# A change to a kernel

A Trainium2 kernel in Tile. Each change is traced through the code before it is run; then its result is given, and at the end why.

## The inputs

From the reference program:

~~~python
D_MODEL = 1024
BATCH = 1
SEQ = 512
DEPTH = 1
CTX_LEN = 256
GRID_W = 64
N_HEADS = 8
HEAD_DIM = 64
V_DIM = 2 * HEAD_DIM
QK_WIDTH = N_HEADS * 2 * HEAD_DIM
ATTN_WIDTH = N_HEADS * V_DIM
POOL_WINDOWS = (2, 4, 8, 16)
POOL_GROUPS = len(POOL_WINDOWS)
POOL_GROUP_DIM = 128
POOL_WIDTH = POOL_GROUPS * POOL_GROUP_DIM
N_BRANCH = 2
D_FF = 2816
ROPE_BASE = 10000.0
ROPE_AXIS_DIM = HEAD_DIM // 2
Q_BLOCK = 128
N_MOD = 9
EPS = 1e-6
Q_OFF = 0
K_OFF = Q_OFF + QK_WIDTH
V_OFF = K_OFF + QK_WIDTH
P_OFF = V_OFF + ATTN_WIDTH
G_OFF = P_OFF + POOL_WIDTH
IN_COLS = G_OFF + N_BRANCH * D_MODEL
kernel_name = "hybrid_diffattn_pool_macaron_dit"
_drawn_inputs = setup_inputs
def setup_inputs(seed: int = 0) -> dict:
    key = jax.random.key(seed)
    ks = jax.random.split(key, 21)
    def nrm(k, shape, s):
        return jax.random.normal(k, shape, jnp.float32) * s
    return {
        "x": nrm(ks[0], (BATCH, SEQ, D_MODEL), 1.0),
        "c": nrm(ks[1], (BATCH, D_MODEL), 1.0),
        "ctx": nrm(ks[2], (BATCH, CTX_LEN, D_MODEL), 1.0),
        "c_ctx": nrm(ks[3], (D_MODEL,), 1.0),
        "w_mod": nrm(ks[4], (DEPTH, D_MODEL, N_MOD * D_MODEL), 0.5 * D_MODEL ** -0.5),
        "b_mod": nrm(ks[5], (DEPTH, N_MOD * D_MODEL), 0.01),
        "g_norm": 1.0 + nrm(ks[6], (DEPTH, 3, D_MODEL), 0.02),
        "w_ffn_gu": nrm(ks[7], (DEPTH, 2, D_MODEL, 2 * D_FF), D_MODEL ** -0.5),
        "w_ffn_down": nrm(ks[8], (DEPTH, 2, D_FF, D_MODEL), D_FF ** -0.5),
        "w_in": nrm(ks[9], (DEPTH, D_MODEL, IN_COLS), D_MODEL ** -0.5),
        "lambda_q1": nrm(ks[10], (DEPTH, HEAD_DIM), 0.1),
        "lambda_k1": nrm(ks[11], (DEPTH, HEAD_DIM), 0.1),
        "lambda_q2": nrm(ks[12], (DEPTH, HEAD_DIM), 0.1),
        "lambda_k2": nrm(ks[13], (DEPTH, HEAD_DIM), 0.1),
        "g_subln": 1.0 + nrm(ks[14], (DEPTH, V_DIM), 0.02),
        "w_pool": nrm(ks[15], (DEPTH, POOL_GROUPS, POOL_GROUP_DIM, POOL_GROUP_DIM), POOL_GROUP_DIM ** -0.5),
        "pool_scale": 1.0 + nrm(ks[16], (DEPTH, POOL_WIDTH), 0.02),
        "w_branch_attn": nrm(ks[17], (DEPTH, ATTN_WIDTH, D_MODEL), ATTN_WIDTH ** -0.5),
        "w_branch_pool": nrm(ks[18], (DEPTH, POOL_WIDTH, D_MODEL), POOL_WIDTH ** -0.5),
        "w_out": nrm(ks[19], (DEPTH, D_MODEL, D_MODEL), D_MODEL ** -0.5),
        "g_final": 1.0 + nrm(ks[20], (D_MODEL,), 0.02),
    }
def setup_inputs(seed=0):
    import zlib
    import numpy as np
    out = dict(_drawn_inputs(seed))
    spreads = {}
    factors = {'b_mod': 5.408,
     'g_norm': 8.0,
     'lambda_q1': 200.0,
     'lambda_k1': 2.924,
     'lambda_q2': 50.704,
     'lambda_k2': 26.168,
     'g_subln': 200.0,
     'pool_scale': 69.341,
     'g_final': 27.467}
    for name, (base, spread) in spreads.items():
        noise = np.random.default_rng([zlib.crc32(name.encode()), seed]).standard_normal(out[name].shape)
        drawn = base * np.exp(spread * noise) if base else spread * noise
        out[name] = jnp.asarray(drawn.astype(out[name].dtype))
    for name, factor in factors.items():
        out[name] = (out[name] * factor).astype(out[name].dtype)
    return out
~~~

## The kernel

This version passes the check below.

~~~python
from collections import deque
from contextlib import ExitStack
import numpy as np
import concourse.bass as bass
import concourse.tile as tile
from concourse import mybir
from concourse._compat import with_exitstack
F32 = mybir.dt.float32
F32R = mybir.dt.float32r
AF = mybir.ActivationFunctionType
ALU = mybir.AluOpType
AX = mybir.AxisListType
PSUM = bass.MemoryType.PSUM
P = 128
D = 1024
KT = D // P
SEQ = 512
CTX = 256
KEYS = SEQ + CTX
FF = 2816
NJ = FF // P
HEADS = 8
WINDOWS = (2, 4, 8, 16)
GRID_W = 64
EPS = 1e-6
OUT_SCALE = 0.8
CHUNKS = (4, 4, 4, 4, 2, 4)
PARTS = 4
FILL_0, FILL_A, FILL_B = 3.9, 2.6, 2.6
Q_COL, K_COL, V_COL, U_COL, G_COL = 0, 1024, 2048, 3072, 3584
V_W = U_COL - V_COL
def shape_constants():
    t = np.arange(SEQ)
    row, col = t // GRID_W, t % GRID_W
    half = 16
    freqs = np.float32(10000.0) ** (-np.arange(half, dtype=np.float32) / np.float32(half))
    cs = np.zeros((2, P, SEQ), np.float32)
    for d in range(P):
        pos = row if (d % 64) < 32 else col
        ang = pos.astype(np.float32) * freqs[d % 16]
        cs[0, d] = np.cos(ang)
        cs[1, d] = np.sin(ang) * np.float32(-1.0 if d % 32 < 16 else 1.0)
    edge = np.zeros((len(WINDOWS), 16), np.float32)
    for g, w in enumerate(WINDOWS):
        lo = np.clip(t - w // 2, 0, SEQ)
        hi = np.clip(t + w - w // 2, 0, SEQ)
        r = np.float32(w) / (hi - lo).astype(np.float32)
        edge[g] = np.concatenate([r[:8], r[-8:]])
    edge = np.ascontiguousarray(np.broadcast_to(edge, (P,) + edge.shape))
    return {"rope": np.ascontiguousarray(cs.transpose(1, 0, 2)), "edge": edge,
            "ident": np.eye(P, dtype=np.float32)}
class Filler:
    def __init__(self):
        self.queue = deque()
        self.debt = 0.0
    def add(self, gen):
        self.queue.append(gen)
    def run(self, us):
        us += self.debt
        while us > 0 and self.queue:
            try:
                us -= next(self.queue[0])
            except StopIteration:
                self.queue.popleft()
        self.debt = us if self.queue else 0.0
    def finish(self, gen):
        while gen in self.queue:
            for _ in self.queue[0]:
                pass
            self.queue.popleft()
        self.debt = 0.0
@with_exitstack
def tile_layer(ctx: ExitStack, tc: tile.TileContext, a: dict, out: bass.AP):
    nc = tc.nc
    pool = lambda name, stack=ctx, **kw: stack.enter_context(
        tc.tile_pool(name=name, reuse_waits="tile", **kw))
    cst = pool("cst", bufs=1)
    wts = pool("wts", bufs=4)
    tmp = pool("tmp", bufs=8)
    hp = pool("hp", bufs=1)
    xo = pool("xo", bufs=1)
    dr = ctx.enter_context(tc.tile_pool(name="dr", bufs=1, space=bass.MemoryType.DRAM))
    LAT, CX = 0, 1
    def f32(ap):
        return ap.bitcast(F32)
    def scratch(n=512):
        t = tmp.tile([P, 512], F32, name="tmp")
        return t[:, 0:n]
    def split(hi, lo, src, lo_engine=None):
        nc.scalar.activation(out=hi, in_=src, func=AF.Copy)
        (lo_engine or nc.vector).tensor_tensor(out=lo, in0=src, in1=f32(hi), op=ALU.subtract)
    def weights(src, lo_engine=None):
        _, k, n = src.shape
        raw = wts.tile([P, 1024], F32, name="w_raw", bufs=3)
        hi = wts.tile([P, 1024], F32R, name="w_hi")
        lo = wts.tile([P, 1024], F32R, name="w_lo")
        v = lambda t: t[:, 0:k * n].rearrange("p (k n) -> p k n", n=n)
        nc.sync.dma_start(out=v(raw), in_=src)
        split(hi[:, 0:k * n], lo[:, 0:k * n], raw[:, 0:k * n], lo_engine)
        return v(hi), v(lo)
    def mm3(outs, wh, wl, acts, start, stop):
        for o, (ah, al) in zip(outs, acts):
            nc.tensor.matmul(out=o, lhsT=wh, rhs=ah, start=start, stop=False)
            nc.tensor.matmul(out=o, lhsT=wh, rhs=al, start=False, stop=False)
        for o, (ah, al) in zip(outs, acts):
            nc.tensor.matmul(out=o, lhsT=wl, rhs=ah, start=False, stop=stop)
        return sum(o.shape[-1] for o in outs) * 3 / 2400.0
    ident = cst.tile([P, P], F32, name="ident")
    c_col, bm_col, gn_col, gf_col, pscale_col, sub_col, NV = 0, 16, 88, 112, 120, 124, 125
    vecs = cst.tile([P, NV], F32, name="vecs")
    nc.sync.dma_start(out=vecs, in_=a["vecs"])
    vec = lambda c: vecs[:, c:c + 1]
    ones = cst.tile([P, P], F32, name="ones")
    nc.vector.memset(ones, 1.0)
    mean_w = cst.tile([P, P], F32, name="mean_w")
    nc.vector.memset(mean_w, 1.0 / D)
    eps = cst.tile([P, 1], F32, name="eps")
    nc.vector.memset(eps, EPS)
    eps_o = cst.tile([P, 1], F32, name="eps_o")
    nc.vector.memset(eps_o, EPS * 2.0 ** -16)
    cond = cst.tile([P, KT, 32], F32, name="cond")
    nc.vector.memset(cond, 0.0)
    dummy = cst.tile([P, 1], F32, name="dummy")
    psum_stack = ExitStack()
    psum = {"ring": pool("ps_a", psum_stack, bufs=7, space=PSUM)}
    ps_m = pool("ps_m", psum_stack, bufs=1, space=PSUM)
    def bank(n=512):
        t = psum["ring"].tile([P, 512], F32, name="ps")
        return t[:, 0:n]
    def table(func, after):
        nc.scalar.activation(out=dummy, in_=after[:, 0:1], func=func, scale=0.0, bias=eps)
    table(AF.Silu, eps)
    for s in range(2):
        nc.scalar.activation(out=cond[:, :, s], in_=vecs[:, c_col + 8 * s:c_col + 8 * s + 8], func=AF.Silu)
    gsub = cst.tile([P, 1], F32, name="gsub")
    nc.vector.tensor_scalar(out=gsub, in0=vec(sub_col), scalar1=OUT_SCALE * 2.0 ** -8, scalar2=None, op0=ALU.mult)
    edge = cst.tile([P, 4, 16], F32, name="edge")
    nlam = cst.tile([P, 1], F32, name="nlam")
    def lambdas():
        lrow = scratch(256).rearrange("p (a b) -> p a b", b=64)
        nc.sync.dma_start(out=lrow, in_=a["lams"].broadcast_to([P, 4, 64]))
        lp = scratch(128).rearrange("p (a b) -> p a b", b=64)
        nc.vector.tensor_tensor(out=lp, in0=lrow[:, 0::2, :], in1=lrow[:, 1::2, :], op=ALU.mult)
        ls = cst.tile([P, 2], F32, name="ls")
        nc.vector.tensor_reduce(out=ls, in_=lp, axis=AX.X, op=ALU.add)
        nc.scalar.activation(out=ls, in_=ls, func=AF.Exp)
        nc.vector.tensor_tensor(out=nlam, in0=ls[:, 1:2], in1=ls[:, 0:1], op=ALU.subtract)
        nc.vector.tensor_scalar(out=nlam, in0=nlam, scalar1=-0.2, scalar2=None, op0=ALU.add)
    mods = cst.tile([P, 72, 2], F32, name="mods")
    half = cst.tile([P, 48], F32, name="half")
    nc.vector.memset(half, 0.0)
    nc.vector.memset(half[:, 16:32], 1.0)
    class StartMods:
        def __init__(self, part):
            self.part, self.tiles = part, {}
        def load(self, kt):
            wm = sw.tile([P, 2, 4, W0], F32, name="wm")
            nc.sync.dma_start(out=wm, in_=a["wm0"][self.part][:, kt:kt + 2].rearrange("p k h (l w) -> p k (h l) w", w=W0))
            for q in range(2):
                self.tiles[kt + q] = wm[:, q]
        def step(self, kt):
            if kt == 0:
                self.acc = ps_m.tile([P, 512], F32, name="acc")
            for j in range(4):
                nc.tensor.matmul(out=self.acc[32 * j:32 * j + 32, 0:W0], lhsT=cond[:, kt, :],
                                 rhs=self.tiles[kt][:, j, :], start=(kt == 0), stop=(kt == KT - 1))
        def finish(self):
            row = scratch(W0)
            nc.vector.tensor_copy(out=row, in_=self.acc[:, 0:W0])
            tp = bank(P)
            nc.tensor.transpose(out=tp, in_=row, identity=ident)
            b0 = 2 * self.part
            nc.vector.tensor_tensor(
                out=mods[:, 0:2 * KT].rearrange("p (h b) s -> p h b s", h=2)[:, :, b0:b0 + 2, :],
                in0=tp.rearrange("p (h l c) -> p h l c", h=2, l=2)[:, :, :, 0:2],
                in1=vecs[:, bm_col:bm_col + 2 * KT].rearrange("p (h b) -> p h b", h=2)[:, :, b0:b0 + 2]
                .unsqueeze(3).broadcast_to([P, 2, 2, 2]), op=ALU.add)
    class Mod:
        def __init__(self, i, pool_, streams, after=None):
            self.i, self.pool, self.streams, self.after = i, pool_, streams, after
        def step(self, kt):
            if kt % 2 == 0:
                self.wm = self.pool.tile([P, 2, D], F32, name="wm")
                if self.after is not None:
                    nc.gpsimd.tensor_copy(out=self.wm[:, 0, 0:1], in_=self.after)
                nc.gpsimd.dma_start(out=self.wm, in_=a["wm"][self.i - 2, kt // 2])
            if kt == 0:
                self.acc = [self.pool.tile([P, D], F32, name="macc", bufs=3) for _ in self.streams]
            for s, acc in zip(self.streams, self.acc):
                wm, c = self.wm[:, kt % 2], cond[:, kt, s:s + 1]
                if kt:
                    nc.vector.scalar_tensor_tensor(out=acc, in0=wm, scalar=c, in1=acc, op0=ALU.mult, op1=ALU.add)
                else:
                    nc.vector.tensor_scalar(out=acc, in0=wm, scalar1=c, scalar2=None, op0=ALU.mult)
        def total(self):
            n, w = len(self.streams), D // 4
            ps = ps_m.tile([P, 512], F32, name="acc")[:, 0:w]
            for j in range(4):
                for s in range(n):
                    nc.tensor.matmul(out=ps[32 * j:32 * j + 32, :], lhsT=half[:, 16 - 16 * s:48 - 16 * s],
                                     rhs=self.acc[s][:, j * w:(j + 1) * w], start=(s == 0), stop=(s == n - 1))
            self.row = scratch(w)
            nc.scalar.activation(out=self.row, in_=ps, func=AF.Copy)
        def finish(self):
            n = len(self.streams)
            tp = bank(8 * n)
            for c in range(2):
                nc.tensor.matmul(out=tp[:, 4 * n * c:4 * n * (c + 1)], lhsT=self.row[:, c * P:(c + 1) * P],
                                 rhs=ident[:, 0::32 // n], start=True, stop=True)
            b = 8 * self.i
            nc.vector.tensor_tensor(
                out=mods[:, b:b + 8, 0:n].rearrange("p (l c) s -> p l c s", c=2),
                in0=tp.rearrange("p (c l s) -> p l c s", c=2, s=n),
                in1=vecs[:, bm_col + b:bm_col + b + 8].rearrange("p (l c) -> p l c", c=2).unsqueeze(3)
                .broadcast_to([P, 4, 2, n]), op=ALU.add)
    def mod(i, kt, s):
        return mods[:, 8 * i + kt, s:s + 1]
    def scale_vec(i, norm, kts=range(KT), ns=2):
        n = len(kts)
        t = mods[:, 8 * i + kts[0]:8 * i + kts[0] + n, 0:ns]
        g = vecs[:, gn_col + 8 * norm + kts[0]:gn_col + 8 * norm + kts[0] + n]
        nc.vector.scalar_tensor_tensor(out=t, in0=t, scalar=1.0, in1=g.unsqueeze(2).broadcast_to([P, n, ns]),
                                       op0=ALU.add, op1=ALU.mult)
    def gate_vec(i, ns=2):
        t = mods[:, 8 * i:8 * i + 8, 0:ns]
        nc.vector.tensor_scalar(out=t, in0=t, scalar1=0.5, scalar2=None, op0=ALU.mult)
    def square_acc(acc, x, first):
        if first:
            nc.scalar.activation(out=acc, in_=x, func=AF.Square)
        else:
            sq = scratch(x.shape[-1])
            nc.scalar.activation(out=sq, in_=x, func=AF.Square)
            nc.vector.tensor_tensor(out=acc, in0=acc, in1=sq, op=ALU.add)
    def spread(cols):
        n = cols.shape[-1]
        o = bank(n * P)
        for t in range(n):
            nc.tensor.transpose(out=o[:, t * P:(t + 1) * P], in_=cols[:, t:t + 1].broadcast_to([P, P]), identity=ident)
        return o
    def norm_rows(acc):
        n = acc.shape[-1]
        m = bank(n)
        nc.tensor.matmul(out=m, lhsT=mean_w, rhs=acc, start=True, stop=True)
        r = scratch(n)
        nc.scalar.activation(out=r, in_=m, func=AF.Sqrt, bias=eps)
        nc.vector.reciprocal(out=r, in_=r)
        return r
    def norm_apply(x, r, scale, shift, hi, lo, use_pool):
        t = scratch(x.shape[-1])
        nc.vector.scalar_tensor_tensor(out=t, in0=x, scalar=scale, in1=r, op0=ALU.mult, op1=ALU.mult)
        if use_pool:
            nc.scalar.activation(out=t, in_=t, func=AF.Identity, bias=shift)
            split(hi, lo, t, nc.gpsimd)
        else:
            nc.scalar.activation(out=hi, in_=t, func=AF.Identity, bias=shift)
            nc.vector.scalar_tensor_tensor(out=lo, in0=t, scalar=shift, in1=f32(hi), op0=ALU.add, op1=ALU.subtract)
    class Norm:
        def __init__(self, acc, xs, x0, s, scale_i, shift_i, h):
            self.acc, self.xs, self.x0, self.s, self.scale_i, self.shift_i, self.h = acc, xs, x0, s, scale_i, shift_i, h
        def stats(self):
            self.r = norm_rows(self.acc)
        def apply(self, kts, use_pool=True):
            x0, n, s = self.x0, self.acc.shape[-1], self.s
            for kt in kts:
                norm_apply(self.xs[kt][:, x0:x0 + n], self.r, mod(self.scale_i, kt, s), mod(self.shift_i, kt, s),
                           self.h[kt][:, 0, x0:x0 + n], self.h[kt][:, 1, x0:x0 + n], use_pool)
        def inserts(self, first):
            r = {first: self.stats}
            later = KT - 1 - first
            for q in range(later):
                kts = range(KT * q // later, KT * (q + 1) // later)
                r[first + 1 + q] = lambda kts=kts: self.apply(kts)
            return r
    hl = [hp.tile([P, 2, SEQ], F32R, name=f"hl{k}") for k in range(KT)]
    def stream_tile():
        t = xo.tile([P, KT, SEQ], F32, name="xo")
        return t, [t[:, k, :] for k in range(KT)]
    xl_all, xl = stream_tile()
    hctx_stack = ExitStack()
    hcp = pool("hcp", hctx_stack, bufs=1, side="right")
    HCW = CTX + 8
    hc_new = lambda: [hcp.tile([P, 2, HCW], F32R, name=f"hc{k}")[:, :, 0:CTX] for k in range(KT)]
    hc = hc_new()
    def h_act(h, kt, t0, t1):
        return h[kt][:, 0, t0:t1], h[kt][:, 1, t0:t1]
    class Hidden:
        def __init__(self, w_gu, j, apool, streams):
            self.w_gu, self.j, self.apool, self.streams = w_gu, j, apool, streams
            self.w = [None, None]
            self.ps = [None, None]
        def prepare(self, part):
            self.w[part] = weights(self.w_gu[part * NJ + self.j, 0])
        def products(self, part, kts, which=None):
            if self.w[part] is None:
                self.prepare(part)
            if self.ps[part] is None:
                self.ps[part] = [bank(n) for _, _, n in self.streams]
            wh, wl = self.w[part]
            idx = range(len(self.streams)) if which is None else which
            us = 0
            for kt in kts:
                us += mm3([self.ps[part][i] for i in idx], wh[:, kt, :], wl[:, kt, :],
                          [h_act(self.streams[i][0], kt, self.streams[i][1], self.streams[i][1] + self.streams[i][2])
                           for i in idx], kt == 0, kt == KT - 1)
            return us
        def close(self):
            total = sum(n for _, _, n in self.streams)
            self.hi = self.apool.tile([P, total], F32R, name="act_hi")
            self.lo = self.apool.tile([P, total], F32R, name="act_lo")
            off = 0
            for i, (_, _, n) in enumerate(self.streams):
                g = scratch(n)
                nc.scalar.activation(out=g, in_=self.ps[0][i], func=AF.Silu)
                nc.vector.tensor_tensor(out=g, in0=g, in1=self.ps[1][i], op=ALU.mult)
                split(self.hi[:, off:off + n], self.lo[:, off:off + n], g)
                off += n
            return self
        def all(self, between=None):
            self.products(0, range(KT))
            if between:
                between()
            self.products(1, range(KT))
            return self.close()
    no_after = lambda *_: None
    def ffn_down(w_down, j0, acts, spans, after=no_after, held=None, lo_engine=None):
        n = len(acts)
        held = {} if held is None else held
        for i in range(KT):
            i0 = i - i % 2
            if i0 not in held:
                held[i0] = weights(w_down[i0 // 2, 0, :, j0:j0 + n], lo_engine)
            wh, wl = held[i0]
            ws = slice((i - i0) * P, (i - i0 + 1) * P)
            outs = [bank(s[1]) for s in spans]
            for k in range(n):
                mm3(outs, wh[:, k, ws], wl[:, k, ws],
                    [(acts[k].hi[:, o:o + m], acts[k].lo[:, o:o + m]) for o, m, *_ in spans],
                    k == 0, k == n - 1)
            for po, (o, m, xs, x0, gate_i, s) in zip(outs, spans):
                xa = xs[i][:, x0:x0 + m]
                nc.vector.scalar_tensor_tensor(out=xa, in0=po, scalar=mod(gate_i, i, s), in1=xa,
                                               op0=ALU.mult, op1=ALU.add)
                after(i, s, x0, xa)
            yield i
    def run(gen, inserts=None):
        for i in gen:
            if inserts and i in inserts:
                inserts[i]()
    def ffn_chunks(w_gu, w_dn, apool, streams, spans, first, between, last):
        j, prev = 0, None
        for ci, nj in enumerate(CHUNKS):
            acts = []
            for jj in range(nj):
                acts.append(first.pop(0) if first else Hidden(w_gu, j + jj, apool, streams).all(between))
                if between:
                    between(ci, jj)
                if prev and (jj == nj - 1 if ci == len(CHUNKS) - 1 else jj == 0):
                    run(ffn_down(w_dn, *prev, spans), between and {2: between, 5: between})
            prev = (j, acts)
            j += nj
        last(*prev)
    class Stats:
        def __init__(self):
            self.acc = {}
        def __call__(self, i, s, x0, xa):
            if i == 0:
                self.acc[s, x0] = scratch(xa.shape[-1])
            square_acc(self.acc[s, x0], xa, i == 0)
    ffn_stack = ExitStack()
    xcp = pool("xcp", ffn_stack, bufs=1)
    xc_all = xcp.tile([P, KT, CTX], F32, name="xc")
    xc = [xc_all[:, k, :] for k in range(KT)]
    start_stack = ExitStack()
    sp = pool("sp", start_stack, bufs=4)
    W0 = D // (2 * PARTS)
    sw = pool("sw", start_stack, bufs=3 * PARTS)
    nc.sync.dma_start(out=xc_all, in_=a["cT"])
    for hf in range(2):
        ks = slice(4 * hf, 4 * hf + 4)
        nc.sync.dma_start(out=xl_all[:, ks], in_=a["xT"][:, ks])
    nc.scalar.dma_start(out=ident, in_=a["ident"])
    first_groups = [StartMods(p) for p in range(PARTS)]
    for kt in range(0, KT, 2):
        first_groups[0].load(kt)
    ssq = cst.tile([P, 6], F32, name="ssq")
    ss = bank(6)
    sqs = {}
    for s, xs, n in ((CX, xc, CTX), (LAT, xl, SEQ)):
        acc = sp.tile([P, n], F32, name=f"sq{s}", bufs=1)
        for kt in range(KT):
            if kt == 0:
                nc.scalar.activation(out=acc, in_=xs[kt], func=AF.Square)
            else:
                sq = sp.tile([P, SEQ], F32, name="sq")[:, 0:n]
                nc.scalar.activation(out=sq, in_=xs[kt], func=AF.Square)
                nc.vector.tensor_tensor(out=acc, in0=acc, in1=sq, op=ALU.add)
        for t in range(n // P):
            i = 2 * (1 - s) + t
            nc.tensor.matmul(out=ss[:, i:i + 1], lhsT=acc[:, t * P:(t + 1) * P], rhs=mean_w[:, 0:1], start=True, stop=True)
    nc.scalar.activation(out=ssq, in_=ss, func=AF.Sqrt, bias=eps)
    nc.vector.reciprocal(out=ssq, in_=ssq)
    rs = {}
    for s, i0, n in ((CX, 0, 2), (LAT, 2, 4)):
        rs[s] = scratch(n * P)
        nc.scalar.activation(out=rs[s], in_=spread(ssq[:, i0:i0 + n]), func=AF.Copy)
    w_gu1, w_dn1 = a["gu"][0], a["dn"][0]
    both = [(hl, 0, SEQ), (hc, 0, CTX)]
    KP = KT // PARTS
    first = [Hidden(w_gu1, j, None, both) for j in range(2)]
    early = [(first[0], 0), (first[0], 1), (first[1], 0)]
    for kt in range(KT):
        first_groups[0].step(kt)
    first_groups[0].finish()
    for p in range(PARTS):
        kts = range(p * KP, (p + 1) * KP)
        if p < len(early):
            early[p][0].prepare(early[p][1])
        if p + 1 < PARTS:
            for kt in range(0, KT, 2):
                first_groups[p + 1].load(kt)
        scale_vec(1, 0, kts)
        for kt in kts:
            for s, xs, h in ((CX, xc, hc), (LAT, xl, hl)):
                norm_apply(xs[kt], rs[s], mod(1, kt, s), mod(0, kt, s), h[kt][:, 0, :], h[kt][:, 1, :], False)
        pieces = [(u, kt) for n, u in enumerate(early) if n <= p for kt in (range((p + 1) * KP) if n == p else kts)]
        pieces.sort(key=lambda q: q[1])
        if p + 1 < PARTS:
            g = first_groups[p + 1]
            for kt in range(KT):
                for (h_, part), k in pieces[len(pieces) * kt // KT:len(pieces) * (kt + 1) // KT]:
                    h_.products(part, [k])
                g.step(kt)
            g.finish()
        else:
            for (h_, part), k in pieces:
                h_.products(part, [k])
    start_stack.close()
    modp = pool("modp", ffn_stack, bufs=2)
    actp = pool("actp", ffn_stack, bufs=7)
    for h_ in first:
        h_.apool = actp
    first[0].close()
    first[1].products(1, range(KT))
    first[1].close()
    pending = []
    for i in range(2, 9):
        m = Mod(i, modp, (LAT, CX) if i < 5 else (LAT,), hl[KT - 1][:, 0, 0:1].bitcast(F32) if i == 2 else None)
        pending += [(m.step, kt) for kt in range(KT)] + [(m.total,), (m.finish,)]
    early_done = lambda: len(pending) <= 60
    def between(ci=None, jj=None):
        for _ in range(2 if early_done() or jj == 1 or ci == 1 else 1):
            if pending:
                f, *arg = pending.pop(0)
                f(*arg)
        if (ci, jj) == (1, 0):
            gate_vec(2)
        if (ci, jj) == (len(CHUNKS) - 1, 0):
            assert not pending
            scale_vec(4, 1)
            scale_vec(7, 2, ns=1)
            gate_vec(8, 1)
            nc.sync.dma_start(out=edge, in_=a["edge"])
            lambdas()
    def last1(j0, acts):
        nonlocal hl, hc
        hl = [hp.tile([P, 2, SEQ], F32R, name=f"hl{k}") for k in range(KT)]
        hc = hc_new()
        st, held = Stats(), {}
        run(ffn_down(w_dn1, j0, acts, [(SEQ, CTX, xc, 0, 2, CX)], st, held, nc.gpsimd), {1: lambda: table(AF.Sqrt, st.acc[CX, 0])})
        run(ffn_down(w_dn1, j0, acts, [(0, 256, xl, 0, 2, LAT)], st, held),
            Norm(st.acc[CX, 0], xc, 0, CX, 4, 3, hc).inserts(1))
        run(ffn_down(w_dn1, j0, acts, [(256, 256, xl, 256, 2, LAT)], st, held),
            Norm(st.acc[LAT, 0], xl, 0, LAT, 4, 3, hl).inserts(1))
        return Norm(st.acc[LAT, 256], xl, 256, LAT, 4, 3, hl)
    norm_last = []
    ffn_chunks(w_gu1, w_dn1, actp, both, [(0, SEQ, xl, 0, 2, LAT), (SEQ, CTX, xc, 0, 2, CX)],
               first, between, lambda *p: norm_last.append(last1(*p)))
    x_dram = dr.tile([KT, P, SEQ], F32, name="x_dram")
    psum_stack.close()
    ffn_stack.close()
    psum_att = ExitStack()
    psum["ring"] = pool("ps_b", psum_att, bufs=4, space=PSUM)
    ps_s = pool("ps_s", psum_att, bufs=2, space=PSUM)
    att = ExitStack()
    rp = pool("rp", att, bufs=1)
    vp = pool("vp", att, bufs=12)
    qp = pool("qp", att, bufs=2)
    ep = pool("ep", att, bufs=4)
    pp = pool("pp", att, bufs=1)
    sm = pool("sm", att, bufs=4)
    rope = rp.tile([P, 2, SEQ], F32, name="rope")
    nc.sync.dma_start(out=rope, in_=a["rope"])
    swap = [(i + 16) % 32 for i in range(32)]
    top, bot = slice(0, 64), slice(64, 128)
    def in_unit(col):
        return a["wi"][col // P - (V_W // P if col >= U_COL else 0), 0]
    def projection(col, streams, done, lo_engine=None):
        wh, wl = weights(in_unit(col), lo_engine)
        outs = []
        for h, t0, n in streams:
            o = bank(n)
            outs.append(o)
            for kt in range(KT):
                us = mm3([o], wh[:, kt, :], wl[:, kt, :], [h_act(h, kt, t0, t0 + n)], kt == 0, kt == KT - 1)
                if kt == KT - 1:
                    done(len(outs) - 1, o)
                yield us
    def rotate(src, eng):
        sh = scratch()
        nc.vector.stream_shuffle(sh, src, swap)
        eng.tensor_tensor(out=sh, in0=sh, in1=rope[:, 1, :], op=ALU.mult)
        t = scratch()
        nc.vector.tensor_tensor(out=t, in0=src, in1=rope[:, 0, :], op=ALU.mult)
        eng.tensor_tensor(out=t, in0=t, in1=sh, op=ALU.add)
        return t
    qk, v = {}, {}
    def keys(hd):
        k = qp.tile([P, 2, KEYS], F32R, name="k")
        qk.setdefault(hd, {})["k"] = k
        off = nc.gpsimd if hd else nc.vector
        def done(i, o):
            sl = slice(0, CTX) if i == 0 else slice(CTX, KEYS)
            t, eng = (o, nc.vector) if i == 0 else (rotate(o, off), off)
            split(k[top, 0, sl], k[bot, 0, sl], t[top], eng)
            split(k[bot, 1, sl], k[top, 1, sl], t[bot], eng)
        yield from projection(K_COL + hd * P, [(hc, 0, CTX), (hl, 0, SEQ)], done, off)
    def queries(hd):
        q = qp.tile([P, 2, SEQ], F32R, name="q")
        ql = qp.tile([P, SEQ], F32R, name="ql")
        qk.setdefault(hd, {}).update(q=q, ql=ql)
        off = nc.gpsimd if hd else nc.vector
        def done(i, o):
            t = rotate(o, off)
            nc.vector.tensor_scalar(out=t, in0=t, scalar1=0.125, scalar2=None, op0=ALU.mult)
            for c, own, other in ((0, top, bot), (1, bot, top)):
                split(q[own, c, :], ql[own, :], t[own], off)
                nc.scalar.activation(out=q[other, c, :], in_=t[own], func=AF.Copy)
        yield from projection(Q_COL + hd * P, [(hl, 0, SEQ)], done, off)
    def values(quarter):
        parts = [weights(a["wv"][quarter, i], nc.gpsimd if quarter else nc.vector) for i in range(2)]
        v[quarter] = []
        for t in range(6):
            h, t0 = (hc, t * P) if t < 2 else (hl, (t - 2) * P)
            o = bank(256)
            for kt in range(KT):
                hh, hlo = h_act(h, kt, t0, t0 + P)
                vh, vl = (w[:, kt % 4, :] for w in parts[kt // 4])
                nc.tensor.matmul(out=o, lhsT=hh, rhs=vh, start=(kt == 0), stop=False)
                nc.tensor.matmul(out=o, lhsT=hh, rhs=vl, start=False, stop=False)
                nc.tensor.matmul(out=o, lhsT=hlo, rhs=vh, start=False, stop=(kt == KT - 1))
                if kt == KT - 1:
                    vh = vp.tile([P, 256], F32R, name="v_hi")
                    vl = vp.tile([P, 256], F32R, name="v_lo")
                    split(vh, vl, o)
                    v[quarter].append((vh, vl))
                if kt % 2:
                    yield 0.65
    v0 = values(0)
    for _ in range(8):
        next(v0)
    norm_last[0].stats()
    for kt in range(KT):
        next(v0)
        norm_last[0].apply([kt])
    nc.sync.dma_start(out=x_dram.rearrange("k p t -> p k t"), in_=xl_all)
    table(AF.Exp, norm_last[0].r)
    _, o_raw = stream_tile()
    def part_of(gen, n):
        for _ in range(n):
            yield next(gen)
    fill = Filler()
    for g in (v0, keys(0), queries(0)):
        for _ in g:
            pass
    need = {}
    for hd in range(1, HEADS):
        for g in (keys(hd), queries(hd)):
            fill.add(g)
            need[hd] = g
        if hd % 2:
            vg = values((hd + 1) // 2) if hd + 1 < HEADS else None
        if vg:
            fill.add(part_of(vg, 12))
    u_ps = {}
    us = []
    PAD = 8
    def pool_windows(g, u):
        w = WINDOWS[g]
        cur, ln, step = u, SEQ + 2 * PAD, 1
        while step < w:
            nxt = hcp.tile([P, SEQ + 2 * PAD], F32, name=f"hc{4 + (g % 2) * 2 + (0 if step in (1, 4) else 1)}")
            nc.gpsimd.tensor_tensor(out=nxt[:, 0:ln - step], in0=cur[:, 0:ln - step], in1=cur[:, step:ln], op=ALU.add)
            cur, ln, step = nxt, ln - step, 2 * step
        b0 = PAD - w // 2
        for c0, e0 in ((0, 0), (SEQ - 8, 8)):
            cs_ = slice(b0 + c0, b0 + c0 + 8)
            nc.vector.tensor_tensor(out=cur[:, cs_], in0=cur[:, cs_], in1=edge[:, g, e0:e0 + 8], op=ALU.mult)
        u = u[:, PAD:PAD + SEQ]
        nc.vector.scalar_tensor_tensor(out=u, in0=cur[:, b0:b0 + SEQ], scalar=1.0 / w, in1=u,
                                       op0=ALU.mult, op1=ALU.subtract)
        return u
    def u_proj(g):
        def done(i, o):
            u = hcp.tile([P, SEQ + 2 * PAD], F32, name=f"hc{g}")
            nc.vector.memset(u[:, 0:PAD], 0.0)
            nc.vector.memset(u[:, PAD + SEQ:], 0.0)
            nc.scalar.activation(out=u[:, PAD:PAD + SEQ], in_=o, func=AF.Copy)
            us.append(pool_windows(g, u))
        yield from projection(U_COL + g * P, [(hl, 0, SEQ)], done, nc.gpsimd)
    def scores(hd, qi):
        q, ql, k = qk[hd]["q"], qk[hd]["ql"], qk[hd]["k"]
        qs = slice(qi * P, (qi + 1) * P)
        st = sm.tile([P, 8], F32, name="st")
        e = []
        for c, own in ((0, top), (1, bot)):
            s = ps_s.tile([P, 2, 512], F32, name="sc")
            for n in range(2):
                ks = slice(n * 384, (n + 1) * 384)
                nc.tensor.matmul(out=s[:, n, 0:384], lhsT=q[:, c, qs], rhs=k[:, c, ks], start=True, stop=False)
                nc.tensor.matmul(out=s[:, n, 0:384], lhsT=ql[own, qs], rhs=k[own, c, ks], start=False, stop=True)
            s = s[:, :, 0:384]
            mx = st[:, c:c + 1]
            nc.vector.tensor_reduce(out=mx, in_=s, axis=AX.XY, op=ALU.max, negate=True)
            ec = ep.tile([P, 2, 384], F32, name="e")
            nc.scalar.activation(out=ec, in_=s, func=AF.Exp, bias=mx, accum_out=st[:, 2 + c:3 + c])
            e.append(ec)
        nc.vector.reciprocal(out=st[:, 4:6], in_=st[:, 2:4])
        nc.vector.tensor_tensor(out=st[:, 6:7], in0=st[:, 5:6], in1=nlam, op=ALU.mult)
        nc.scalar.activation(out=e[1], in_=e[1], func=AF.Copy, scale=st[:, 6:7])
        nc.vector.scalar_tensor_tensor(out=e[0], in0=e[0], scalar=st[:, 4:5], in1=e[1], op0=ALU.mult, op1=ALU.add)
        return e[0].rearrange("p a b -> p (a b)")
    pt = {}
    def flip(hd, qi, prob):
        if qi % 2 == 0:
            for n, kk in (("a", 4), ("b", 2)):
                pt[n] = (pp.tile([P, kk, 256], F32R, name=f"p{n}_hi"), pp.tile([P, kk, 256], F32R, name=f"p{n}_lo"))
        c0 = (qi % 2) * P
        for n, k0, kk in (("a", 0, 4), ("b", 4, 2)):
            tp = bank(kk * P)
            for j in range(kk):
                nc.tensor.transpose(out=tp[:, j * P:(j + 1) * P], in_=prob[:, (k0 + j) * P:(k0 + j + 1) * P],
                                    identity=ident)
            hi, lo = (t[:, :, c0:c0 + P] for t in pt[n])
            split(hi, lo, tp.rearrange("p (k q) -> p k q", q=P))
    def attend(hd, half):
        ve = (hd % 2) * P
        o = bank(256)
        for t in range(6):
            vh, vl = v[hd // 2][t]
            ph, pl = pt["a"] if t < 4 else pt["b"]
            mm3([o], vh[:, ve:ve + P], vl[:, ve:ve + P], [(ph[:, t % 4, :], pl[:, t % 4, :])], t == 0, t == 5)
        nc.vector.tensor_scalar(out=o_raw[hd][:, half * 256:(half + 1) * 256], in0=o, scalar1=2.0 ** 66,
                                scalar2=-2.0 ** 66, op0=ALU.min, op1=ALU.max)
    osum = cst.tile([P, HEADS, 4], F32, name="osum")
    def head_squares(hd):
        sq = scratch()
        nc.scalar.activation(out=sq, in_=o_raw[hd], func=AF.Square, scale=2.0 ** -8)
        ss = bank(4)
        for t in range(4):
            nc.tensor.matmul(out=ss[:, t:t + 1], lhsT=sq[:, t * P:(t + 1) * P], rhs=ones[:, 0:1], start=True, stop=True)
        nc.vector.tensor_copy(out=osum[:, hd, :], in_=ss)
    def head_scale(h0, h1):
        ss = osum[:, h0:h1, :]
        r = cst.tile([P, HEADS, 4], F32, name="orms")[:, 0:h1 - h0, :]
        nc.scalar.activation(out=r, in_=ss, func=AF.Sqrt, scale=1.0 / P, bias=eps_o)
        nc.vector.reciprocal(out=r, in_=r)
        nc.vector.scalar_tensor_tensor(out=ss, in0=ss, scalar=2.0 ** 112, in1=r, op0=ALU.is_lt, op1=ALU.mult)
    def head_norm(hd):
        o = o_raw[hd]
        nc.vector.scalar_tensor_tensor(out=o, in0=o, scalar=gsub, in1=spread(osum[:, hd, :]), op0=ALU.mult, op1=ALU.mult)
    prev = None
    fill.run(FILL_0)
    for hd in range(HEADS):
        if hd:
            fill.finish(need[hd])
        if hd == HEADS - 1:
            for g in range(4):
                fill.add(u_proj(g))
        for qi in range(4):
            prob = scores(hd, qi)
            fill.run(FILL_A)
            if prev:
                flip(*prev)
                fill.run(FILL_B)
                if prev[1] % 2:
                    attend(prev[0], prev[1] // 2)
            if hd and qi == 1:
                head_squares(hd - 1)
            if hd == HEADS - 1 and qi == 3:
                head_scale(0, HEADS - 1)
            prev = (hd, qi, prob)
    while fill.queue:
        fill.run(100)
    flip(*prev)
    def mm_group(wsrc, acts):
        wh, wl = weights(wsrc)
        o = bank()
        k = len(acts)
        for kt in range(k):
            mm3([o], wh[:, kt, :], wl[:, kt, :], [acts[kt]], kt == 0, kt == k - 1)
        return o
    def gates(i, dst):
        hact = [h_act(hl, kt, 0, SEQ) for kt in range(KT)]
        for b in range(2):
            nc.scalar.activation(out=dst[b], in_=mm_group(in_unit(G_COL + b * D + i * P), hact), func=AF.Sigmoid)
        return dst
    sig = {0: gates(0, [scratch(), scratch()])}
    attend(HEADS - 1, 1)
    for hd in range(HEADS - 1):
        head_norm(hd)
    att.close()
    psum_att.close()
    psum["ring"] = pool("ps_c", bufs=8, space=PSUM)
    br = ExitStack()
    def pair(n, p=None):
        p = p or yp
        return p.tile([P, SEQ], F32R, name=f"{n}_hi"), p.tile([P, SEQ], F32R, name=f"{n}_lo")
    yp4 = pool("yp4", br, bufs=1)
    pin = []
    for g in range(4):
        t = pair(f"y{4 + g}", yp4)
        split(*t, us[g])
        pin.append(t)
    hctx_stack.close()
    op = pool("op", br, bufs=1)
    yp = pool("yp", br, bufs=1)
    sgp = pool("sgp", br, bufs=3)
    head_squares(HEADS - 1)
    head_scale(HEADS - 1, HEADS)
    oh = [(op.tile([P, SEQ], F32R, name=f"o_hi{k}"), op.tile([P, SEQ], F32R, name=f"o_lo{k}")) for k in range(HEADS)]
    new_sig = lambda: [sgp.tile([P, SEQ], F32, name=f"sg{b}") for b in range(2)]
    sig[1] = gates(1, new_sig())
    head_norm(HEADS - 1)
    for k in range(HEADS):
        split(*oh[k], o_raw[k])
    wph, wpl = weights(a["wpool"])
    po = []
    for g in range(4):
        o = bank()
        mm3([o], wph[:, g, :], wpl[:, g, :], [pin[g]], True, True)
        t = scratch()
        nc.vector.tensor_scalar(out=t, in0=o, scalar1=vec(pscale_col + g), scalar2=None, op0=ALU.mult)
        po.append(pair(f"po{g}"))
        split(*po[g], t)
    sig[2] = gates(2, new_sig())
    xl_all, xl = stream_tile()
    nc.sync.dma_start(out=xl_all, in_=x_dram.rearrange("k p t -> p k t"))
    ys = []
    for i in range(KT):
        sa, sp_ = sig.pop(i)
        p_ps = mm_group(a["wp"][i, 0], po)
        nc.vector.tensor_tensor(out=sp_, in0=sp_, in1=p_ps, op=ALU.mult)
        a_ps = mm_group(a["wa"][i, 0], oh)
        nc.vector.tensor_tensor(out=sa, in0=sa, in1=a_ps, op=ALU.mult)
        nc.vector.tensor_tensor(out=sa, in0=sa, in1=sp_, op=ALU.add)
        ys.append(pair(f"y{i}", yp4 if i >= 4 else yp))
        split(*ys[i], sa)
        if i + 3 < KT:
            sig[i + 3] = gates(i + 3, new_sig())
    hl = [hp.tile([P, 2, SEQ], F32R, name=f"hl{k}") for k in range(KT)]
    st = Stats()
    def merge_out(t0):
        for i in range(KT):
            wh, wl = weights(a["wo"][i, 0], nc.gpsimd if i % 2 else nc.vector)
            o = bank(256)
            for kt in range(KT):
                mm3([o], wh[:, kt, :], wl[:, kt, :], [tuple(y[:, t0:t0 + 256] for y in ys[kt])], kt == 0, kt == KT - 1)
            xa = xl[i][:, t0:t0 + 256]
            nc.vector.scalar_tensor_tensor(out=xa, in0=o, scalar=mod(5, i, LAT), in1=xa, op0=ALU.mult, op1=ALU.add)
            st(i, LAT, t0, xa)
            yield i
    run(merge_out(0), {4: lambda: table(AF.Sqrt, st.acc[LAT, 0])})
    run(merge_out(256), Norm(st.acc[LAT, 0], xl, 0, LAT, 7, 6, hl).inserts(0))
    br.close()
    ap2 = pool("ap2", bufs=8)
    fp = pool("fp", bufs=2)
    w_gu2, w_dn2 = a["gu"][1], a["dn"][1]
    lat = [(hl, 0, SEQ)]
    first = [Hidden(w_gu2, j, ap2, [(hl, 0, 256), (hl, 256, 256)]) for j in range(2)]
    norm_last = Norm(st.acc[LAT, 256], xl, 256, LAT, 7, 6, hl)
    first[0].products(0, range(KT), [0])
    norm_last.stats()
    first[0].products(1, range(KT), [0])
    norm_last.apply(range(KT))
    first[1].products(0, range(KT), [0])
    table(AF.Silu, norm_last.r)
    for h_, part in ((first[0], 0), (first[0], 1)):
        h_.products(part, range(KT), [1])
    first[0].close()
    first[1].products(0, range(KT), [1])
    first[1].products(1, range(KT))
    first[1].close()
    class Final:
        def __init__(self, t0, st):
            self.t0, self.st, self.xg, self.tp = t0, st, {}, {}
        def __call__(self, i, s, x0, xa):
            self.st(i, s, x0, xa)
            xg = fp.tile([P, 256], F32, name=f"xg{i}")
            nc.vector.tensor_scalar(out=xg, in0=xa, scalar1=vec(gf_col + i), scalar2=None, op0=ALU.mult)
            self.xg[i] = xg
        def flip(self, i):
            for tt in range(2):
                if i % 4 == 0:
                    self.tp[tt, i // 4] = bank()
                nc.tensor.transpose(out=self.tp[tt, i // 4][:, (i % 4) * P:(i % 4 + 1) * P],
                                    in_=self.xg[i][:, tt * P:(tt + 1) * P], identity=ident)
        def scale(self):
            acc = self.st.acc[LAT, self.t0]
            m = bank(2)
            for tt in range(2):
                nc.tensor.matmul(out=m[:, tt:tt + 1], lhsT=acc[:, tt * P:(tt + 1) * P], rhs=mean_w[:, 0:1],
                                 start=True, stop=True)
            r = fp.tile([P, 2], F32, name="fr")
            nc.scalar.activation(out=r, in_=m, func=AF.Sqrt, bias=eps)
            nc.vector.reciprocal(out=r, in_=r)
            for hf in range(2):
                for tt in range(2):
                    res = fp.tile([P, 512], F32, name=f"res{hf}{tt}")
                    if tt:
                        nc.scalar.activation(out=res, in_=self.tp[tt, hf], func=AF.Copy, scale=r[:, tt:tt + 1])
                    else:
                        nc.vector.tensor_scalar(out=res, in0=self.tp[tt, hf], scalar1=r[:, tt:tt + 1], scalar2=None,
                                                op0=ALU.mult)
                    tok = self.t0 + tt * P
                    (nc.scalar if tt else nc.sync).dma_start(out=out[tok:tok + P, hf * 512:(hf + 1) * 512], in_=res)
    def last2(j0, acts):
        st, held = Stats(), {}
        f = [Final(0, st), Final(256, st)]
        run(ffn_down(w_dn2, j0, acts, [(0, 256, xl, 0, 8, LAT)], f[0], held),
            {i: (lambda i=i: (f[0].flip(i - 1), i == 1 and table(AF.Sqrt, st.acc[LAT, 0]))) for i in range(1, KT)})
        steps = {i: (lambda i=i: f[1].flip(i - 1)) for i in range(3, KT)}
        steps[0] = lambda: (f[0].flip(KT - 1), f[0].scale())
        steps[2] = lambda: (f[1].flip(0), f[1].flip(1))
        run(ffn_down(w_dn2, j0, acts, [(256, 256, xl, 256, 8, LAT)], f[1], held), steps)
        f[1].flip(KT - 1)
        f[1].scale()
    ffn_chunks(w_gu2, w_dn2, ap2, lat, [(0, SEQ, xl, 0, 8, LAT)], first, None, last2)
def lay_out(v):
    def units(w, k, n):
        r, c = w.shape
        return w.reshape(r // (k * P), k, P, c // n, n).transpose(3, 0, 2, 1, 4)
    def rows(t):
        return t.reshape(-1, P)
    w_mod, w_in = v["w_mod"][0], v["w_in"][0]
    w0 = D // PARTS
    vecs = [v["c"][0], v["c_ctx"], v["b_mod"][0], v["g_norm"][0], v["g_final"], v["pool_scale"][0], v["g_subln"][0]]
    r = {
        "xT": v["x"][0].T.reshape(KT, P, SEQ).transpose(1, 0, 2),
        "cT": v["ctx"][0].T.reshape(KT, P, CTX).transpose(1, 0, 2),
        "vecs": np.concatenate([rows(t) for t in vecs]).T,
        "lams": np.stack([v[n][0] for n in ("lambda_q1", "lambda_k1", "lambda_q2", "lambda_k2")])[None],
        "wm0": w_mod[:, 0:2 * D].reshape(KT, P, 2, PARTS, w0).transpose(3, 1, 0, 2, 4),
        "wm": units(w_mod[:, 2 * D:], 2, D),
        "gu": np.stack([units(w, KT, P) for w in v["w_ffn_gu"][0]]),
        "dn": np.stack([units(w, NJ, 2 * P) for w in v["w_ffn_down"][0]]),
        "wi": units(np.concatenate([w_in[:, :V_COL], w_in[:, U_COL:]], axis=1), KT, P),
        "wv": units(w_in[:, V_COL:U_COL], 4, 2 * P),
        "wa": units(v["w_branch_attn"][0], KT, P),
        "wp": units(v["w_branch_pool"][0], 4, P),
        "wo": units(v["w_out"][0], KT, P),
        "wpool": v["w_pool"][0].transpose(1, 0, 2),
    }
    r.update(shape_constants())
    return {n: np.ascontiguousarray(t) for n, t in r.items()}
def kernel(**inputs):
    import concourse.bacc as bacc
    from concourse.bass_utils import run_bass_kernel_spmd
    nc = bacc.Bacc("TRN2", target_bir_lowering=False, num_devices=1)
    arrays = lay_out({n: np.asarray(t) for n, t in inputs.items()})
    aps = {n: nc.dram_tensor(f"in_{n}", v.shape, mybir.dt.from_np(v.dtype), kind="ExternalInput").ap()
           for n, v in arrays.items()}
    out = nc.dram_tensor("out", (1, SEQ, D), F32, kind="ExternalOutput").ap()
    with tile.TileContext(nc, schedule_with_timeline_sim=True) as tc:
        tile_layer(tc, aps, out[0])
    r = run_bass_kernel_spmd(nc, [{f"in_{n}": v for n, v in arrays.items()}], core_ids=[0])
    return r.results[0]["out"]
~~~

## The check

Each version is built for the chip and then run in the instruction-level simulator with its race detector on. The run must end, and the outputs must be finite and agree with the reference within bounds. A version can fail by a data race, a semaphore race, a deadlock, NaN or inf, wrong values, a read of memory that it has not written, or a refusal by the build. The simulator fills memory that was never written with NaN and refuses most reads of bytes that still belong to an earlier tile. Tile gives a tile its slot at its first write; tiles of one tag take their slots in the order in which the code first writes them, while other ready work may be reordered; a deadlock over slots is found when the kernel is built.

## Change 1, to the kernel above

~~~diff
--- before.py
+++ after.py
@@ -355,7 +355,7 @@
                 if between:
                     between(ci, jj)
                 if prev and (jj == nj - 1 if ci == len(CHUNKS) - 1 else jj == 0):
-                    run(ffn_down(w_dn, *prev, spans), between and {2: between, 5: between})
+                    run(ffn_down(w_dn, *prev, spans), between and {i: between for i in (1, 3, 5)})
             prev = (j, acts)
             j += nj
         last(*prev)
@@ -445,13 +445,12 @@
     pending = []
     for i in range(2, 9):
         m = Mod(i, modp, (LAT, CX) if i < 5 else (LAT,), hl[KT - 1][:, 0, 0:1].bitcast(F32) if i == 2 else None)
-        pending += [(m.step, kt) for kt in range(KT)] + [(m.total,), (m.finish,)]
-    early_done = lambda: len(pending) <= 60
+        for kts in (((0,), (1, 2), (3,), (4,), (5, 6), (7,)) if i == 2 else ((0, 1), (2, 3), (4, 5), (6, 7))):
+            pending.append([lambda m=m, kt=kt: m.step(kt) for kt in kts])
+        pending += [[m.total], [m.finish]]
     def between(ci=None, jj=None):
-        for _ in range(2 if early_done() or jj == 1 or ci == 1 else 1):
-            if pending:
-                f, *arg = pending.pop(0)
-                f(*arg)
+        for f in pending.pop(0) if pending else ():
+            f()
         if (ci, jj) == (1, 0):
             gate_vec(2)
         if (ci, jj) == (len(CHUNKS) - 1, 0):
~~~

### Trace

1. The diff, in its order.
   - `ffn_chunks`: the insert dict on `ffn_down` goes from keys 2, 5 to keys 1, 3, 5. This adds one `between()` call per run; no tile is touched directly.
   - `pending`: each entry becomes a list of callables. Mod 2 is grouped (0),(1,2),(3),(4),(5,6),(7); mods 3 to 8 go in pairs. `total` and `finish` follow as single entries. The tags reached are `wm` (2 slots), `macc` (3), `acc` in `ps_m` (1), `tmp` (8) and `ps` (7 banks).
   - `early_done` is removed, and `between` pops exactly one entry per call.

2. Do the closures bind correctly? `[lambda m=m, kt=kt: m.step(kt) for kt in kts]` is a list of lambdas, each with its defaults fixed when it is made, so neither a later `m` nor a later `kt` leaks in. `[m.total]` and `[m.finish]` are bound methods of that trip's object. Reusing the name `kts` at this level disturbs nothing: the start loop that read it has ended, and `inserts` has its own `kts`. `early_done` has no reader left. In the second FFN `between` is None, so `between and {...}` is None and `run` skips its inserts.

3. Entry count: mod 2 gives 6 + 2 = 8. Mods 3 to 8 give 6 × (4 + 2) = 36. The sum is 44. Every mod still gets kt 0 to 7 once and in order: 0,1,2,3,4,5,6,7 for mod 2, and four pairs for the others.

4. Is mod 2 complete before `gate_vec(2)` and its first use as a gate? In chunk 0, `first` supplies units 0 and 1, so those make only the explicit call: calls 1 and 2. Units 2 and 3 run `.all(between)` plus the explicit call: calls 3, 4 and 5, 6. `prev` is None, so no `ffn_down` runs. Chunk 1 unit 0 makes call 7 inside `all`, then `between(1, 0)` is call 8. Entries 1 to 6 are the steps, 7 is `total`, 8 is `finish`. The body pops and runs `finish` first, and only then reaches `if (ci, jj) == (1, 0): gate_vec(2)`. The margin is zero calls, but the order is right: `mods[:, 16:24, 0:2]` is written, then halved, then read by the `run(ffn_down(...))` that follows. All of this is build-time Python, so the count does not depend on the schedule.

5. Does `assert not pending` at (5, 0) hold? Chunk 0 makes 6 calls. Chunks 1, 2 and 3 each make 4 × 2 + 3 = 11, reaching 17, 28 and 39. Chunk 4 makes 2 × 2 + 3 = 7, reaching 46. Chunk 5 unit 0 makes calls 47 and 48. Entry 44 is popped in chunk 4, and calls 45 to 48 meet the empty list and iterate over `()`. The last chunk runs its `ffn_down` only at `jj == nj - 1`, so it adds nothing earlier. The assertion holds, and `scale_vec(4, 1)`, `scale_vec(7, 2, ns=1)` and `gate_vec(8, 1)` read columns that `finish` has written.

6. Could a grouped step ask for a `wm` slot whose holder still has unemitted readers? Tile n is read at kt = 2n and 2n + 1, and the next tile is first written at kt = 2n + 2. Group (1,2) reads the first tile at kt 1 before kt 2 writes the second; group (5,6) has the same shape; (0,1) reads only its own tile. With two slots, the third `wm` waits on readers already emitted. The GpSimd copy from `after` still precedes the DMA into the same tile, and Tile orders that overlap.

7. `macc`: mod 2 takes two of three slots; mod 3 takes the third and then one from mod 2. Mod 2's last reader is its `total` matmul, emitted before mod 3's step 0. Mod 4 repeats this, and mods 5 to 8 need one each. Every slot wait points backwards in emission order, so no cycle forms.

8. `total` and `finish` now always fall in separate calls. Does `self.row`, a `tmp` slot, live too long? Between two neighbouring calls the most scratch emitted is one `close`, two tiles for the two streams, while `ffn_down` here uses `no_after` and takes none. Row plus two is three of eight. The single `acc` bank is released by the ScalarE copy within `total`, before the next `total` exists.

9. PSUM ring: inside `all`, the call lies between parts, so `ps[0]` holds two banks and `finish` takes a third; part 1 then takes two, making five of seven at most. Inside `ffn_down`, an insert runs after the pair of output banks has had its VectorE reads emitted, whether i is 1, 3 or 5. The matmuls of `finish` own their bank, so, as the Trainium skill states on PSUM, their `start` clearing of written bits stays within that bank and disturbs no open group elsewhere. `total` writes four separate quadrants, each opened by its own start at s = 0, and nothing in it is split across calls.

10. Late uses: `last1` reads mods 2, 3 and 4, all finished by then. The new `hl` tiles wait on readers emitted earlier, including mod 2's `after` copy, which ended by call 6. No operand shape, dtype or engine changes, and no tile grows.

11. The riskiest place is `gate_vec(2)` on the eighth call, with no spare entry. It is closed by the pop loop standing before the `(1, 0)` test and by mod 2 having exactly eight entries. The 44 entries against 48 calls also fit the assertion. No race, unwritten read or slot cycle emerged, so the forecast is that the version builds and matches the reference.

Verdict before the run: it passes the check (chance of passing: 96 in 100).

### Result

The version passed the check.

## Why change 1 passed

A near version read memory that it had not written, or went out of bounds:

~~~text
RuntimeError: Attempt to read data for sbuf tensor mods_99 (id: 17) accessed memory that's uninitialized
~~~

From that version to this one:

~~~diff
--- before.py
+++ after.py
@@ -446,13 +446,10 @@
     for i in range(2, 9):
         m = Mod(i, modp, (LAT, CX) if i < 5 else (LAT,), hl[KT - 1][:, 0, 0:1].bitcast(F32) if i == 2 else None)
-        pending += [(m.step, kt) for kt in range(KT)] + [(m.total,), (m.finish,)]
-    early_done = lambda: len(pending) <= 60
+        for kts in (((0,), (1, 2), (3,), (4,), (5, 6), (7,)) if i == 2 else ((0, 1), (2, 3), (4, 5), (6, 7))):
+            pending.append([lambda m=m, kt=kt: m.step(kt) for kt in kts])
+        pending += [[m.total], [m.finish]]
     def between(ci=None, jj=None):
-        for _ in range(2 if early_done() or jj == 1 or ci == 1 else 1):
-            if pending:
-                f, *arg = pending.pop(0)
-                f(*arg)
-                if not arg:
-                    break
+        for f in pending.pop(0) if pending else ():
+            f()
         if (ci, jj) == (1, 0):
             gate_vec(2)
~~~

The place most easily broken is `gate_vec(2)` at `(ci, jj) == (1, 0)`: it reads, and halves in place, the `mods` columns that only mod 2's `finish` writes before it. In this version mod 2 makes exactly eight entries, six step groups, `[m.total]` and `[m.finish]`. The calls up to and including `between(1, 0)` are eight: two for chunk 0's given units, four for its other two, then two in chunk 1. `for f in pending.pop(0) if pending else ():` takes one entry per call and stands before the test, so `finish` comes first.

The near version counts differently. Its pops are 1, 2, 1, 1, 1, 1, 1, which take kt 0 to 7 in seven calls. The eighth call may pop twice because `ci == 1`, but it pops `total`, and `if not arg: break` ends the loop. `finish` stays queued while `gate_vec(2)` reads the columns. That fits the message, `sbuf tensor mods_99 ... uninitialized`; it names the tensor but not the reading instruction, which is likely this `tensor_scalar`. The deciding rule comes from the code and the message: the columns of a tile that such an instruction reads must be written, in emitted order, before that read. Chip behaviour: not run.

The trace in hindsight. The forecast was right. Step 4 decided it, counting eight entries against eight calls with `finish` run before the gate; the near version's failure lies at exactly that point. Recounting gives 44 entries, with calls at 6, 39, 46 and 48 through the chunks, so step 5's assertion holds as stated. The pass settles, for the simulator, the slot and bank doubts of steps 6 to 9.

To carry over. When a change regroups a queue of deferred emission steps, count the pops by hand up to each fixed point that reads their results, including early exits, and check that the writing step is emitted before that read.
